# A change to a kernel

A Trainium2 kernel in raw Bass. Each change is traced through the code before it is run; then its result is given, and at the end why.

## The inputs

From the reference program:

~~~python
D_MODEL = 1024
BATCH = 1
SEQ = 256
DEPTH = 2
HEAD_DIM = 64
SWA_HEADS = 6
SWA_KV_HEADS = 2
SWA_WINDOW = 128
SWA_BLOCK = 128
SSD_HEADS = 6
SSD_HEAD_DIM = 64
SSD_D_INNER = SSD_HEADS * SSD_HEAD_DIM
SSD_GROUPS = 2
SSD_STATE = 64
SSD_CONV = 5
SSD_CHUNK = 128
DIFF_HEADS = 4
DIFF_QK_DIM = 32
DIFF_V_DIM = 2 * DIFF_QK_DIM
DIFF_Q_BLOCK = 128
N_ALIBI_HEADS = SWA_HEADS + DIFF_HEADS
A_Q_DIM = SWA_HEADS * HEAD_DIM
A_KV_DIM = SWA_KV_HEADS * HEAD_DIM
SSD_BC_DIM = SSD_GROUPS * SSD_STATE
SSD_CONV_DIM = SSD_D_INNER + 2 * SSD_BC_DIM
SSD_DT_DIM = 2 * SSD_HEADS
DIFF_QK_WIDTH = DIFF_HEADS * 2 * DIFF_QK_DIM
DIFF_V_WIDTH = DIFF_HEADS * DIFF_V_DIM
D_IN = A_Q_DIM + 2 * A_KV_DIM + SSD_D_INNER + SSD_CONV_DIM + SSD_DT_DIM + 2 * DIFF_QK_WIDTH + DIFF_V_WIDTH
D_MIX = A_Q_DIM + SSD_D_INNER + DIFF_V_WIDTH
N_EXPERT_GROUPS = 4
EXPERTS_PER_GROUP = 8
N_EXPERTS = N_EXPERT_GROUPS * EXPERTS_PER_GROUP
EXPERT_TOP_K = 2
D_FF_EXPERT = 512
NORM_EPS = 1e-6
~~~

The reference program's inputs, by name, type and shape:

~~~text
x: float32 [1, 256, 1024]
attn_norm_w: float32 [2, 1024]
w_in: float32 [2, 1024, 2444]
swa_sink: float32 [2, 6]
ssd_conv_w: float32 [2, 5, 640]
ssd_conv_b: float32 [2, 640]
ssd_dt_bias: float32 [2, 2, 6]
ssd_a_log: float32 [2, 2, 6]
ssd_d: float32 [2, 6]
ssd_norm_w: float32 [2, 384]
diff_lambda: float32 [2, 4, 32]
diff_subln_w: float32 [2, 64]
w_out: float32 [2, 1024, 1024]
ffn_norm_w: float32 [2, 1024]
w_router_group: float32 [2, 1024, 4]
b_router_group: float32 [2, 4]
w_router_expert: float32 [2, 1024, 32]
b_router_expert: float32 [2, 32]
w_gate: float32 [2, 32, 1024, 512]
w_up: float32 [2, 32, 1024, 512]
w_down: float32 [2, 32, 512, 1024]
final_norm_w: float32 [1024]
~~~

## The kernel

This version passes the check below. Parts that the changes do not touch are left out, as marked.

~~~python
import math
from contextlib import ExitStack
import concourse.bass as bass
from concourse import mybir
ALU = mybir.AluOpType
ACT = mybir.ActivationFunctionType
AX_X = mybir.AxisListType.X
F32 = mybir.dt.float32
BF16 = mybir.dt.bfloat16
I32 = mybir.dt.int32
P = 128
DEPTH, SEQ, D = 2, 256, 1024
TT = SEQ // P
KC = D // P
EPS = 1e-6
NEG = -1e30
A_H, A_KV, A_D = 6, 2, 64
REP = A_H // A_KV
WINDOW = 128
S_H, S_P, S_N, S_G, TAPS = 6, 64, 64, 2, 5
S_IN = S_H * S_P
S_REP = S_H // S_G
C_H, C_QK, C_V = 4, 32, 64
A_Q, A_K = A_H * A_D, A_KV * A_D
S_CONV = S_IN + 2 * S_G * S_N
CC = S_CONV // P
O_AQ = 0
O_AK = O_AQ + A_Q
O_AV = O_AK + A_K
O_Z = O_AV + A_K
O_XBC = O_Z + S_IN
O_DT = O_XBC + S_CONV
O_CQ = O_DT + 2 * S_H
O_CK = O_CQ + 2 * C_H * C_QK
O_CV = O_CK + 2 * C_H * C_QK
D_IN = O_CV + C_H * C_V
D_MIX = A_Q + S_IN + C_H * C_V
MC = D_MIX // P
SLOPE = [2.0 ** (-8.0 * (i + 1) / (A_H + C_H)) for i in range(A_H + C_H)]
A_SCALE, C_SCALE = A_D ** -0.5, C_QK ** -0.5
W_IN_PIECES = [(O_XBC, 512), (O_XBC + 512, O_CK - O_XBC - 512), (O_AQ, O_AV), (O_AV, O_XBC - O_AV), (O_CK, D_IN - O_CK)]
W_OUT_PIECES = [(0, 512), (512, 512)]
OUT_ROWS = MC // 2
PIECES = len(W_IN_PIECES) + len(W_OUT_PIECES)
PW = 512
NG, EPG = 4, 8
NE = NG * EPG
FF = 512
FC = FF // P
SLOTS = 32
NQ = P // SLOTS
GQ, DQ = FF // NQ, D // NQ
MORE = SEQ // SLOTS - 1
HALF = KC // 2
CHUNK = KC * PW
RING = 8
WEIGHTS = ([("in", n) for n in range(len(W_IN_PIECES))] + [("out", n) for n in range(len(W_OUT_PIECES))]
           + [(part, e) for e in range(NE) for part in ("gate", "up", "down")])
PLACE = {c: n for n, c in enumerate(WEIGHTS)}
K_AN, K_FN, K_CW, K_CB = 0, KC, 2 * KC, 2 * KC + CC * TAPS
NCOL = K_CB + CC
R_SN = 0
R_SL = R_SN + S_IN
R_D = R_SL + C_V
R_DTB = R_D + S_H
R_AL = R_DTB + 2 * S_H
R_SK = R_AL + 2 * S_H
R_LP = R_SK + A_H
R_LI = R_LP + 4 * C_QK
R_RB = R_LI + 2
NROW = R_RB + NG + NE
ORDER = """
    sq xn xT.0 xT.1 xT.2 xT.3 xT.4 xT.5 xT.6 xT.7 par xbc.0 conv.0 silu.0 xbc.1 xbc.2 conv.1 xbc.3 silu.1 conv.2
    conv.3 xbc.4 dt silu.2 conv.4 cq.0 xs.0 cq.1 aq.0 silu.3 dta aq.1 xs.1 lam silu.4 aq.2 cum ak cb.0 xdt cb.1 sc.0
    nm.0 row.0.0 row.0.1 sc.1 vz.0 nm.1 row.1.0 y.0 pT.0 row.1.1 row.2.0 row.2.1 sc.2 y.1 row.3.0 row.3.1 zs.0 sc.3
    pT.1 y.2 nm.2 vz.1 nm.3 y.3 row.4.0 row.4.1 sc.4 row.5.0 zs.1 row.5.1 ck.0 y.4 ck.1 nm.4 sc.5 pT.2 y.5 pT.3 sc.6
    cv nm.5 oa.0 ybn pT.4 pT.5 sc.7 oa.1 yT.0 sc.8 nm.6 yT.1 oa.2 sc.9 sc.10 nm.7 sc.11 pT.6 outA.0 sc.12 pT.7
    outA.1 nm.8 sc.13 od.0 od.1 nm.9 pT.8 outA.2 pT.9 od.2 od.3 ycn outA.3 cT outB.0 outB.1 outB.2
    outB.3 xc2.0 xc2.1 xc2.2 xc2.3 fT.0 fT.1 fT.2 fT.3 sq2 xn2 lg seed route rank hot ov
"""
STEPS = [(name, *map(int, index)) for name, *index in (step.split(".") for step in ORDER.split())]
ON_PE = {"xT", "xbc", "dt", "cq", "aq", "ak", "cum", "xs", "cb", "row", "sc", "y", "vz", "pT", "ck", "cv", "oa", "od",
         "yT", "cT", "outA", "outB", "fT", "lg", "seed", "rank", "ov"}
ON_DVE = {"xc2", "hot", "sq", "xn", "par", "lam", "dt", "dta", "conv", "silu", "cum", "xdt", "row", "sc", "nm", "y", "zs", "ybn", "ycn", "sq2",
          "xn2", "lg", "route", "rank", "ov"}
ON_ACT = {"sq", "xn", "par", "lam", "dta", "silu", "row", "sc", "vz", "zs", "pT", "ck", "cv", "oa", "od", "yT", "cT", "cq",
          "aq", "ak", "xs", "cb", "sq2", "xn2", "route"}
def shared(step):
    return step[0] in ("xT", "xbc", "fT")
def on(engine, step):
    if engine == "pe":
        return step[0] in ON_PE
    if shared(step):
        return (step[1] % 2 == 0) == (engine == "act")
    return step[0] in (ON_DVE if engine == "dve" else ON_ACT)
COUNT = {e: {} for e in ("pe", "act", "dve")}
for _e in COUNT:
    for _s in STEPS:
        if on(_e, _s):
            COUNT[_e][_s] = len(COUNT[_e]) + 1
FREED_BY = [("xbc", 3), ("cq", 1), ("ak",), ("vz", 1), ("cv",), ("outA", NQ - 1), ("outB", NQ - 1)]
PE_STEPS = list(COUNT["pe"])
FIRST_OUT = PE_STEPS.index(("outA", 0))
BANK, HELD = {}, {}
_last, _n = {}, 0
for _i, _s in enumerate(PE_STEPS):
    if _s[0] == "seed":
        continue
    if _s[0] in ("outA", "outB"):
        BANK[_s] = _s[1]
    elif _s[0] == "ov":
        BANK[_s] = 7
    else:
        BANK[_s] = _n % 8 if _i < FIRST_OUT else 4 + _n % 4
        _n += 1
    if BANK[_s] in _last and _s[0] != "outB":
        HELD[_s] = _last[BANK[_s]]
    _last[BANK[_s]] = _s
def reader(step):
    if shared(step):
        return "act" if step[1] % 2 == 0 else "dve"
    return "dve" if step[0] in ("dt", "cum", "sc", "y", "lg", "rank", "ov") else "act"
def build_encoder(nc, x_in, cols, rows, w_in, w_out, w_router, w_gate, w_up, w_down, final_w, out):
    with ExitStack() as ctx:
        def sem(name):
            return ctx.enter_context(nc.semaphore(name))
        base = [-(-nc.sbuf_base // 64) * 64]
        def sb(name, shape, dt=F32, at=None):
            size = math.prod(shape[1:]) * (2 if dt == BF16 else 4)
            here = at[0] if at is not None else base[0]
            t = nc.alloc_sbuf_tensor_at(name, shape, dt, offset=here)
            (at if at is not None else base)[0] = here + -(-size // 64) * 64
            return t
        x = sb("x", [P, TT, D])
        ring = sb("ring", [P, RING, CHUNK])
        wr = sb("wr", [P, KC, NG + NE])
        colp = sb("colp", [P, NCOL])
        fnk = sb("fnk", [P, KC])
        rowp = sb("rowp", [P, NROW])
        ident = sb("ident", [P, P])
        identb = sb("identb", [P, P], BF16)
        upto = sb("upto", [P, P])
        since = sb("since", [P, P])
        before = sb("before", [P, P])
        ones = sb("ones", [P, P])
        smask = sb("smask", [P, 2, P], BF16)
        dist = sb("dist", [P, TT * P + P])
        distw = sb("distw", [P, TT * P + P])
        iota = sb("iota", [P, SEQ + SLOTS])
        tie = sb("tie", [P, NE])
# ... lines 151 to 156 left out
        xdt = sb("xdt", [P, 2, TT, S_IN], at=q)
        pbuf2 = sb("pbuf2", [P, TT, SEQ], at=q)
        hT = sb("hT", [P, KC, SEQ], at=m)
        mixT = hT
        aqT = sb("aqT", [P, REP, SEQ], at=m)
        akT = sb("akT", [P, SEQ], at=m)
        cqT = sb("cqT", [P, 2, SEQ], at=m)
        ckT = sb("ckT", [P, 2, SEQ], at=m)
        q = [m[0]]
        PAD = SEQ + TAPS - 1
# ... lines 167 to 171 left out
        E = [sb(f"E{i}", [P, 3, P], at=q) for i in range(2)]
        vz = sb("vz", [P, TT, PW], at=m)
        cv = sb("cv", [P, TT, C_H * C_V], at=m)
        pbuf = [sb("pbuf0", [P, TT, SEQ], at=m), sb("pbuf1", [P, TT, SEQ], at=m), pbuf2]
        ptb = [sb(f"ptb{i}", [P, TT, SEQ], at=m) for i in range(2)]
# ... lines 177 to 181 left out
        dta = sb("dta", [P, TT, 2 * S_H], at=m)
        sp = sb("sp", [P, 4, TT * 2 * S_H], at=m)
        cum = sb("cum", [P, TT, 3, 2 * S_H], at=m)
        den = sb("den", [P, 14, TT], at=m)
        nmx = sb("nmx", [P, 3, 14, TT], at=m)
        aneg = sb("aneg", [P, 2 * S_H], at=m)
        taps = sb("taps", [P, CC * (TAPS + 1)], at=m)
        nsink = sb("nsink", [P, A_H], at=m)
        lam = sb("lam", [P, 4], at=m)
# ... lines 191 to 205 left out
        R = sb("R", [P, TT, NE], at=m2)
        W = sb("W", [P, TT, NE], at=m2)
# ... lines 208 to 227 left out
        ps = [ctx.enter_context(nc.psum_tensor(f"ps{i}", [P, 512], F32)) for i in range(8)]
        b_prep, b_gate, b_places, b_y = ps[4], ps[5], ps[6], ps[7]
        done = {e: sem(f"{e}_step_done") for e in ("pe", "act", "dve")}
# ... lines 231 to 235 left out
        M = {n: sem(n) for n in names}
        V = {n: sem("extra_" + n) for n in names}
        sums_read_dve, sums_read_act = sem("sums_read_dve"), sem("sums_read_act")
        final_act, final_dve, fw_loaded, stored = sem("final_act"), sem("final_dve"), sem("fw_loaded"), sem("stored")
        NCONST = 21
        def nth(li, who, *steps):
            return li * len(COUNT[who]) + max(COUNT[who][step] for step in steps)
        def chunk(li, part, n):
            c = li * len(WEIGHTS) + PLACE[part, n]
            return c % RING, landed[c % RING], 16 * (c // RING + 1)
        def gate_half(li, e):
            return int(chunk(li, "gate", e)[0] > chunk(li, "up", e)[0]) * GQ
        def passes_before(eng, e):
            return eng.value_load(more[0:1, NE + e:NE + e + 1], min_val=0, max_val=DEPTH * 2 * SEQ // SLOTS)
        def extra_passes(eng, e):
            return eng.value_load(more[0:1, e:e + 1], min_val=0, max_val=MORE)
        block = ctx.enter_context(nc.Block())
        @block.sync
        def _(sp_):
# ... lines 255 to 271 left out
            def wait_freed(li, part, n):
                if part in ("in", "out"):
                    step = FREED_BY[n if part == "in" else len(W_IN_PIECES) + n]
                    sp_.wait_ge(done["pe"], nth(li, "pe", step))
                else:
                    sp_.wait_ge(M["down_mm" if part == "down" else "hidden_mm"], li * NE + n + 1)
            def load_params(li):
                sp_.dma_start(colp[:, :], cols[li, :, :]).then_inc(params_ready, 16)
                sp_.dma_start(rowp[:, :], rows[li, :].partition_broadcast(P)).then_inc(params_ready, 16)
                sp_.dma_start(wr[:, :, :], w_router[li, :, :].rearrange("(k p) n -> p k n", p=P)).then_inc(params_ready, 16)
                for b in range(KC):
                    sp_.dma_start(fnk[b::KC, :], cols[li, :, K_FN + b:K_FN + b + 1].rearrange("(k a) o -> a (k o)", k=KC),
                                  allow_slow_non_contiguous=True
                                  ).then_inc(params_ready, 16)
# ... lines 286 to 308 left out
            def put(ins):
                n[0] += 1
                ins.then_inc(consts_ready, 1)
            def sync():
                pool.wait_ge(consts_ready, n[0])
# ... lines 314 to 360 left out
        def _(pe):
            mm, tr = nc.tensor.matmul, nc.tensor.transpose
            pe.wait_ge(ident_ready, 2)
            def gather(S, picks):
                for t in range(TT):
                    for j in range(NQ):
                        last = mm(b_prep[j * SLOTS:(j + 1) * SLOTS, 0:DQ], picks[:, t, :], xh[:, t, j * DQ:(j + 1) * DQ],
                                  start=(t == 0), stop=(t == TT - 1))
                last.then_inc(S["gather_mm"], 1)
            def places(S, weighted):
                for t in range(TT):
                    last = tr(b_places[:, t * P:(t + 1) * P], weighted[:, t, :], ident[:, :])
                last.then_inc(S["places_mm"], 1)
            def hidden(S, tokens, li, e):
                (a, a_signal, a_count), (b, b_signal, b_count) = chunk(li, "gate", e), chunk(li, "up", e)
                low, high = min(a, b), max(a, b)
                pe.wait_ge(a_signal, a_count)
                pe.wait_ge(b_signal, b_count)
                for k in range(KC):
                    for j in range(NQ):
                        o = k * FF + j * GQ
                        last = mm(b_gate[j * SLOTS:(j + 1) * SLOTS, 0:2 * GQ], tokens[:, k, :],
                                  ring[:, low:high + 1:high - low, o:o + GQ], start=(k == 0), stop=(k == KC - 1))
                last.then_inc(S["hidden_mm"], 1)
            def down(S, li, e):
                slot, signal, count = chunk(li, "down", e)
                pe.wait_ge(signal, count)
                for c in range(FC):
                    for j in range(NQ):
                        o = c * D + j * DQ
                        last = mm(b_y[j * SLOTS:(j + 1) * SLOTS, 0:DQ], actT[:, c * SLOTS:(c + 1) * SLOTS],
                                  ring[:, slot, o:o + DQ], start=(c == 0), stop=(c == FC - 1))
                last.then_inc(S["down_mm"], 1)
            def combine(S, places_, y):
                for t in range(TT):
                    for j in range(NQ):
                        r = slice(j * SLOTS, (j + 1) * SLOTS)
                        last = mm(ps[j][:, t * DQ:(t + 1) * DQ], places_[r, t, :], y[r, :],
                                  start=False, stop=False, skip_group_check=True)
                last.then_inc(S["combined"], 1)
            for li in range(DEPTH):
                def piece(n):
                    part = ("in", n) if n < len(W_IN_PIECES) else ("out", n - len(W_IN_PIECES))
                    slot, signal, count = chunk(li, *part)
                    pe.wait_ge(signal, count)
                    if part[0] == "out":
                        return ring[:, slot, :].rearrange("p (c n) -> p c n", c=OUT_ROWS)
                    return ring[:, slot, 0:KC * W_IN_PIECES[n][1]].rearrange("p (k n) -> p k n", k=KC)
                for s in STEPS:
                    if not on("pe", s):
                        continue
                    kind = s[0]
                    bank = ps[BANK[s]] if s in BANK else None
                    if s in HELD:
                        held = HELD[s]
                        pe.wait_ge(done[reader(held)], nth(li, reader(held), held))
                    if kind == "xT":
                        if s[1] == 0:
                            pe.wait_ge(done["act"], nth(li, "act", ("xn",)))
                            pe.wait_ge(done["dve"], nth(li, "dve", ("xn",)))
                        for t in range(TT):
                            last = tr(bank[:, t * P:(t + 1) * P], xn[:, t, s[1] * P:(s[1] + 1) * P], ident[:, :])
                    elif kind in ("xbc", "cq", "aq", "ak", "ck"):
                        if s == ("xbc", 0):
                            w = piece(0)
                            pe.wait_ge(done["act"], nth(li, "act", ("xT", KC - 2)))
                            pe.wait_ge(done["dve"], nth(li, "dve", ("xT", KC - 1)))
                        elif s == ("xbc", 4):
                            w = piece(1)
                        elif s == ("aq", 0):
                            w = piece(2)
                        elif s == ("ck", 0):
                            w = piece(4)
                        c = s[1] if len(s) > 1 else 0
                        for k in range(KC):
                            if kind == "xbc":
                                lhs = w[:, k, (c % 4) * P:(c % 4 + 1) * P]
                            elif kind == "cq":
                                o = O_CQ - (O_XBC + 512) + c * P
                                lhs = w[:, k, o:o + P]
                            elif kind == "aq":
                                lhs = w[:, k, c * P:(c + 1) * P]
                            elif kind == "ak":
                                lhs = w[:, k, O_AK:O_AK + P]
                            else:
# ... lines 446 to 464 left out
                    elif kind == "cum":
                        pe.wait_ge(consts_ready, NCONST)
                        pe.wait_ge(done["dve"], nth(li, "dve", ("dta",)))
                        for t in range(TT):
                            o = t * 4 * S_H
                            mm(bank[:, o:o + S_H], upto[:, :], dta[:, t, 0:S_H], start=True, stop=True)
                            mm(bank[:, o + S_H:o + 2 * S_H], since[:, :], dta[:, t, S_H:], start=True, stop=True)
                            last = mm(bank[:, o + 2 * S_H:o + 4 * S_H], ones[:, :], dta[:, t, :], start=True, stop=True)
                    elif kind == "xs":
                        pe.wait_ge(done["dve"], nth(li, "dve", ("silu", 2)))
                        t = s[1]
                        for c in range(S_IN // P):
                            last = tr(bank[:, c * P:(c + 1) * P], xc[:, c, t * P:(t + 1) * P], ident[:, :])
                    elif kind == "cb":
                        pe.wait_ge(done["dve"], nth(li, "dve", ("silu", 4)))
                        r = slice(s[1] * S_N, (s[1] + 1) * S_N)
                        for t in range(TT):
                            last = mm(bank[:, t * SEQ:(t + 1) * SEQ], xc[r, 3, t * P:(t + 1) * P], xc[r, 4, :],
                                      start=True, stop=True)
                    elif kind == "row":
                        _, h, d = s
                        tri = (upto, since)[d]
                        c = d * S_H + h
                        pe.wait_ge(done["dve"], nth(li, "dve", ("cum",)))
                        for o, t, masked in ((0, 0, True), (1, 1 - d, False), (2, 1, True)):
                            last = mm(bank[:, o * P:(o + 1) * P], dta[:, t, c:c + 1].broadcast_to([P, P]), tri[:, :],
                                      start=True, stop=not masked)
                            if masked:
                                last = mm(bank[:, o * P:(o + 1) * P], identb[:, :], smask[:, d, :], start=False, stop=True)
                    elif kind == "y":
                        h = s[1]
                        pe.wait_ge(done["dve"], nth(li, "dve", ("row", h, 1), ("xdt",)))
                        hs = slice(h * S_P, (h + 1) * S_P)
                        f, b = E[0], E[1]
                        for t, terms in ((0, ((f, 0, 0), (b, 0, 0), (b, 1, 1))), (1, ((f, 2, 1), (b, 2, 1), (f, 1, 0)))):
                            for n, (e, blk, src) in enumerate(terms):
                                last = mm(bank[:, t * S_P:(t + 1) * S_P], e[:, blk, :], xdt[:, 0 if e is f else 1, src, hs],
                                          start=(n == 0), stop=(n == 2))
                    elif kind == "sc":
                        u = s[1]
                        if u < A_H:
                            if u == 0:
                                pe.wait_ge(done["act"], nth(li, "act", ("ak",)))
                            r = slice((u // REP) * A_D, (u // REP + 1) * A_D)
                            ql, kr = aqT[r, u % REP, :], akT[r, :]
                        else:
                            h, mq = (u - A_H) // 2, (u - A_H) % 2
                            pe.wait_ge(done["act"], nth(li, "act", ("ck", h // 2)))
                            o = (2 * (h % 2) + mq) * C_QK
                            ql, kr = cqT[o:o + C_QK, h // 2, :], ckT[o:o + C_QK, h // 2, :]
                        for t in range(TT):
                            last = mm(bank[:, t * SEQ:(t + 1) * SEQ], ql[:, t * P:(t + 1) * P], kr, start=True, stop=True)
                    elif kind == "pT":
                        h = s[1]
                        pe.wait_ge(done["dve"], nth(li, "dve", ("nm", h)))
                        pb = pbuf[(h if h < A_H else A_H + 2 * (h - A_H)) % 3]
                        for kc in range(TT):
                            for t in range(TT):
                                last = tr(bank[:, kc * SEQ + t * P:kc * SEQ + (t + 1) * P], pb[:, t, kc * P:(kc + 1) * P],
                                          ident[:, :])
                    elif kind == "oa":
                        c = s[1]
                        pe.wait_ge(done["act"], nth(li, "act", ("pT", 2 * c + 1)))
                        for half in range(2):
                            h = 2 * c + half
                            for kc in range(TT):
                                g = h // REP
                                last = mm(bank[half * A_D:(half + 1) * A_D, 0:SEQ], vz[:, kc, g * A_D:(g + 1) * A_D],
                                          ptb[h % 2][:, kc, :], start=(kc == 0), stop=(kc == TT - 1))
                    elif kind == "od":
                        h = s[1]
                        pe.wait_ge(done["act"], nth(li, "act", ("pT", A_H + h)))
                        for t in range(TT):
                            for kc in range(TT):
                                last = mm(bank[:, t * C_V:(t + 1) * C_V], ptb[h % 2][:, kc, t * P:(t + 1) * P],
                                          cv[:, kc, h * C_V:(h + 1) * C_V], start=(kc == 0), stop=(kc == TT - 1))
                    elif kind == "yT":
                        pe.wait_ge(done["dve"], nth(li, "dve", ("ybn",)))
                        for c in range(S_IN // P):
                            last = tr(bank[:, c * P:(c + 1) * P], yb[:, s[1], c * P:(c + 1) * P], ident[:, :])
                    elif kind == "cT":
                        pe.wait_ge(done["dve"], nth(li, "dve", ("ycn",)))
                        for c in range(2):
                            for t in range(TT):
                                last = tr(bank[:, (c * TT + t) * P:(c * TT + t + 1) * P], yc[:, t, c * P:(c + 1) * P], ident[:, :])
                    elif kind in ("outA", "outB"):
                        j = s[1]
                        if s == ("outA", 0):
                            w_half = [piece(len(W_IN_PIECES)), piece(len(W_IN_PIECES) + 1)]
                            pe.wait_ge(done["act"], nth(li, "act", ("oa", 2), ("yT", 1)))
                        elif s == ("outB", 0):
                            pe.wait_ge(done["act"], nth(li, "act", ("cT",)))
                        for t in range(TT):
                            for c in range(2 * REP) if kind == "outA" else range(2 * REP, MC):
                                last = mm(bank[:, t * DQ:(t + 1) * DQ], mixT[:, c, t * P:(t + 1) * P],
                                          w_half[c // OUT_ROWS][:, c % OUT_ROWS, j * DQ:(j + 1) * DQ],
                                          start=(t == 0 and c == 0), stop=(c == MC - 1), skip_group_check=True)
                    elif kind == "fT":
                        if s[1] == 0:
# ... lines 564 to 599 left out
                places(M, Pw[0])
                pe.wait_ge(done["dve"], nth(li, "dve", ("ov",)))
                for e in range(NE):
                    n = first + e + 1
# ... lines 604 to 640 left out
        def _(act):
            A = nc.scalar.activation
            act.wait_ge(x_loaded, 16)
            def act_tanh(S, li, e, n):
                act.wait_ge(S["hidden_mm"], n)
                o = gate_half(li, e)
                A(th[:, :], b_gate[:, o:o + GQ], ACT.Tanh, scale=0.5).then_inc(S["tanh_ready"], 1)
            def y_copy(S, y, n):
                act.wait_ge(S["down_mm"], n)
                A(y[:, :], b_y[:, 0:DQ], ACT.Copy).then_inc(S["y_copied"], 1)
            def places_copy(S, to, n):
                act.wait_ge(S["places_mm"], n)
                A(to[:, :, :].rearrange("p t c -> p (t c)"), b_places[:, 0:SEQ], ACT.Copy).then_inc(S["places_copied"], 1)
            for li in range(DEPTH):
                if li > 0:
                    act.wait_ge(sums_read_dve, li)
                for s in STEPS:
# ... lines 658 to 683 left out
                    elif kind == "dta":
                        act.wait_ge(done["dve"], nth(li, "dve", ("dt",)))
                        last = A(sp[:, 2, :], sp[:, 1, :], ACT.Exp)
                    elif kind == "xT":
# ... lines 688 to 692 left out
                    elif kind == "silu":
                        act.wait_ge(done["dve"], nth(li, "dve", ("conv", s[1])))
                        if s[1] > 0:
                            act.wait_ge(done["dve"], nth(li, "dve", ("silu", s[1] - 1)))
                        last = A(tmp[:, 0:SEQ], xc[:, s[1], :], ACT.Tanh)
                    elif kind == "cq":
# ... lines 699 to 705 left out
                    elif kind == "cb":
                        last = A(CBs[:, s[1], :, :].rearrange("p a b -> p (a b)"), bank[:, :], ACT.Copy)
                    elif kind == "xs":
                        last = A(xtok[:, s[1], :], bank[:, 0:S_IN], ACT.Copy)
                    elif kind == "vz":
                        last = A(vz[:, s[1], :], bank[:, :], ACT.Copy)
                    elif kind == "cv":
                        last = A(cv[:, :, :].rearrange("p t n -> p (t n)"), bank[:, :], ACT.Copy)
                    elif kind == "zs":
                        act.wait_ge(done["dve"], nth(li, "dve", ("silu", 4))) if s[1] == 0 else act.wait_ge(done["dve"], nth(li, "dve", ("zs", 0)))
                        last = A(tmp[:, :], vz[:, s[1], A_K:], ACT.Tanh, scale=0.5)
                    elif kind == "row":
                        _, h, d = s
                        c = d * S_H + h
                        act.wait_ge(done["dve"], nth(li, "dve", ("cum",)))
                        if h == 0 and d == 0:
                            act.wait_ge(done["pe"], nth(li, "pe", ("xs", 1)))
                        if h > 0:
                            act.wait_ge(done["pe"], nth(li, "pe", ("y", h - 1)))
                        A(E[d][:, 0, :], bank[:, 0:P], ACT.Exp, bias=cum[:, 0, 0, c:c + 1])
                        A(E[d][:, 1, :], bank[:, P:2 * P], ACT.Exp, bias=cum[:, d, 2, c:c + 1])
                        last = A(E[d][:, 2, :], bank[:, 2 * P:3 * P], ACT.Exp, bias=cum[:, 1, 0, c:c + 1])
                    elif kind == "sc":
                        u = s[1]
                        act.wait_ge(done["dve"], nth(li, "dve", ("sc", u)))
                        pb = pbuf[u % 3]
                        for t in range(TT):
                            last = A(pb[:, t, :], pb[:, t, :], ACT.Exp, bias=nmx[:, 1, u, t:t + 1],
                                     scale=A_SCALE if u < A_H else C_SCALE, accum_out=den[:, u, t:t + 1])
                        if u < A_H:
                            last = A(nmx[:, 2, u, :], nmx[:, 1, u, :], ACT.Exp, bias=rowp[:, R_SK + u:R_SK + u + 1])
                    elif kind == "pT":
                        h = s[1]
                        if h >= 2:
                            if h < A_H:
                                act.wait_ge(done["pe"], nth(li, "pe", ("oa", h // 2 - 1)))
                            elif h < A_H + 2:
                                act.wait_ge(done["pe"], nth(li, "pe", ("oa", 2)))
                            else:
                                act.wait_ge(done["pe"], nth(li, "pe", ("od", h - A_H - 2)))
                        last = A(ptb[h % 2][:, :, :].rearrange("p a b -> p (a b)"), bank[:, :], ACT.Copy)
                    elif kind == "oa":
                        act.wait_ge(done["pe"], nth(li, "pe", ("cv",)))
                        last = A(mixT[:, s[1], :], bank[:, 0:SEQ], ACT.Copy)
                    elif kind == "od":
                        last = A(yc[:, :, s[1] * C_V:(s[1] + 1) * C_V],
                                 bank[:, 0:TT * C_V].rearrange("p (t v) -> p t v", t=TT), ACT.Copy)
                    elif kind == "yT":
                        last = A(mixT[:, REP:2 * REP, s[1] * P:(s[1] + 1) * P],
                                 bank[:, 0:S_IN].rearrange("p (c t) -> p c t", c=S_IN // P), ACT.Copy)
                    elif kind == "cT":
                        last = A(mixT[:, 2 * REP:MC, :].rearrange("p c t -> p (c t)"), bank[:, :], ACT.Copy)
                    elif kind == "fT":
                        for a in range(2):
                            k = 2 * s[1] + a
                            last = A(hT2[:, k, :], bank[:, a * SEQ:(a + 1) * SEQ], ACT.Copy, scale=fnk[:, k:k + 1])
                    elif kind == "route":
                        act.wait_ge(done["dve"], nth(li, "dve", ("lg",)))
                        A(ga[:, 3, :, :], ga[:, 0, :, :], ACT.Exp)
                        last = A(gs[:, 5, :], gs[:, 4, :], ACT.Exp)
                    last.then_inc(done["act"], 1)
                first = li * NE
                places_copy(M, PwT[0], first + 1)
                act.wait_ge(done["dve"], nth(li, "dve", ("ov",)))
                for e in range(NE):
                    n = first + e + 1
# ... lines 772 to 791 left out
        def _(dve):
# ... lines 793 to 810 left out
            def prep(picks, weighted, rank0, e, S):
                both = [P, TT, SLOTS]
                v.tensor_tensor(picks[:, :, :], rank0.unsqueeze(1).broadcast_to(both),
                                R[:, :, e:e + 1].broadcast_to(both), ALU.is_equal).then_inc(S["prep_ready"], 1)
                dve.drain()
                four = [P, TT, NQ, SLOTS]
                return v.tensor_tensor(weighted[:, :, :].rearrange("p t (j s) -> p t j s", j=NQ),
                                       picks[:, :, :].unsqueeze(2).broadcast_to(four),
                                       W[:, :, e:e + 1].unsqueeze(3).broadcast_to(four), ALU.mult).then_inc(S["prep_ready"], 1)
            def activate(S, li, e, n):
                dve.wait_ge(S["tanh_ready"], n)
                o = gate_half(li, e)
                v.scalar_tensor_tensor(gu[:, :], th[:, :], 1.0, b_gate[:, o:o + GQ], ALU.add, ALU.mult)
                dve.drain()
                v.scalar_tensor_tensor(actv[:, :], gu[:, :], 0.5, b_gate[:, GQ - o:2 * GQ - o], ALU.mult, ALU.mult)
                dve.drain()
                v.transpose(actT[:, :].rearrange("p (c s) -> p c s", c=FC), actv[:, :].rearrange("p (q c) -> p c q", c=FC)
                            ).then_inc(S["actT_ready"], 1)
            def tokens_ready(S, to, n):
                dve.wait_ge(S["gather_mm"], n)
                v.transpose(xraw[:, :, :], b_prep[:, 0:DQ].rearrange("p (q k) -> p k q", k=KC))
                dve.drain()
                v.tensor_tensor(to[:, :, :], xraw[:, :, :], fnw[:, :].unsqueeze(2).broadcast_to([P, KC, SLOTS]), ALU.mult
                                ).then_inc(S["xg_ready"], 1)
            for li in range(DEPTH):
                if li > 0:
                    dve.wait_ge(sums_read_act, li)
                for s in STEPS:
# ... lines 839 to 858 left out
                    elif kind == "xc2":
                        j = s[1]
                        cs = slice(j * DQ, (j + 1) * DQ)
                        dve.wait_ge(done["pe"], nth(li, "pe", ("outB", j)))
                        last = v.tensor_tensor(xh[:, :, cs], ps[j][:, :].rearrange("p (t c) -> p t c", t=TT), x[:, :, cs], ALU.add)
                    elif kind == "xn":
# ... lines 865 to 893 left out
                    elif kind == "conv":
                        c = s[1]
                        dve.wait_ge(done["act" if c % 2 == 0 else "dve"], nth(li, "act" if c % 2 == 0 else "dve", ("xbc", c)))
                        k, kb = c * TAPS, CC * TAPS + c
                        v.tensor_scalar(xc[:, c, :], xpad[:, c, 0:SEQ], taps[:, k:k + 1], taps[:, kb:kb + 1], ALU.mult, ALU.add)
# ... lines 899 to 910 left out
                    elif kind == "lam":
                        dve.wait_ge(done["act"], nth(li, "act", ("lam",)))
                        last = v.tensor_scalar(lam[:, 0:1], lam[:, 3:4], lam[:, 2:3], rowp[:, R_LI:R_LI + 1],
                                    ALU.subtract, ALU.subtract)
                    elif kind == "dta":
                        dve.wait_ge(done["act"], nth(li, "act", ("dta",)))
                        n = 2 * S_H
                        z, a, u, c = (sp[:, i, :] for i in range(4))
# ... lines 919 to 939 left out
                    elif kind == "cum":
# ... lines 941 to 945 left out
                        last = v.tensor_tensor(cum[:, :, 2, :], cum[:, :, 1, :], cum[:, :, 0, :], ALU.add)
                    elif kind == "xdt":
                        dve.wait_ge(done["act"], nth(li, "act", ("xs", 1)))
                        for d in range(2):
                            for t in range(TT):
                                last = v.tensor_tensor(
                                    xdt[:, d, t, :].rearrange("p (h i) -> p h i", h=S_H),
                                    xtok[:, t, :].rearrange("p (h i) -> p h i", h=S_H),
                                    dts[:, t, d * S_H:(d + 1) * S_H].unsqueeze(2).broadcast_to([P, S_H, S_P]), ALU.mult)
                    elif kind == "row":
                        dve.wait_ge(done["act"], nth(li, "act", s))
                        _, h, d = s
                        g = h // S_REP
                        if h == 0 and d == 0:
                            dve.wait_ge(done["act"], nth(li, "act", ("cb", 1)))
                        e, cb = E[d], CBs[:, g, :, :]
                        ef = e[:, :, :].rearrange("p b t -> p (b t)")
                        if d == 0:
                            v.tensor_tensor(ef[:, 0:SEQ], ef[:, 0:SEQ], cb[:, 0, :], ALU.mult)
                            last = v.tensor_tensor(ef[:, SEQ:], ef[:, SEQ:], cb[:, 1, P:], ALU.mult)
                        else:
                            v.tensor_tensor(ef[:, 0:P], ef[:, 0:P], cb[:, 0, 0:P], ALU.mult)
                            last = v.tensor_tensor(ef[:, P:], ef[:, P:], cb[:, 1, :], ALU.mult)
                    elif kind == "y":
                        h = s[1]
                        hs = slice(h * S_P, (h + 1) * S_P)
                        last = v.scalar_tensor_tensor(yb[:, :, hs], xtok[:, :, hs], rowp[:, R_D + h:R_D + h + 1],
                                                      bank[:, 0:TT * S_P].rearrange("p (t i) -> p t i", t=TT), ALU.mult, ALU.add)
                    elif kind == "sc":
                        u = s[1]
                        if u >= 3:
                            w = u - 3
                            if w < A_H:
                                dve.wait_ge(done["pe"], nth(li, "pe", ("pT", w)))
                            elif (w - A_H) % 2 == 0:
                                dve.wait_ge(done["pe"], nth(li, "pe", ("pT", A_H + (w - A_H) // 2)))
                        pb = pbuf[u % 3]
                        table, slope = ((distw, SLOPE[u] / A_SCALE) if u < A_H
                                        else (dist, SLOPE[A_H + (u - A_H) // 2] / C_SCALE))
                        for t in range(TT):
                            o = P * (1 - t)
                            v.scalar_tensor_tensor(pb[:, t, :], table[:, o:o + SEQ], slope, bank[:, t * SEQ:(t + 1) * SEQ],
                                                   ALU.mult, ALU.add)
                        dve.drain()
                        v.reduce_max(nmx[:, 0, u, :], pb[:, :, :], AX_X)
                        if u < A_H:
                            dve.drain()
                            last = v.tensor_scalar(nmx[:, 1, u, :], nmx[:, 0, u, :], -A_SCALE, nsink[:, u:u + 1],
                                                   ALU.mult, ALU.min)
                        else:
                            dve.drain()
                            last = v.tensor_scalar(nmx[:, 1, u, :], nmx[:, 0, u, :], -C_SCALE, None, ALU.mult)
                    elif kind == "nm":
                        h = s[1]
                        if h < A_H:
                            u = h
                            dve.wait_ge(done["act"], nth(li, "act", ("sc", u)))
                            v.tensor_tensor(den[:, u, :], den[:, u, :], nmx[:, 2, u, :], ALU.add)
                            dve.drain()
                            v.reciprocal(den[:, u, :], den[:, u, :])
# ... lines 1006 to 1008 left out
                        else:
                            u = A_H + 2 * (h - A_H)
                            dve.wait_ge(done["act"], nth(li, "act", ("sc", u + 1)))
                            p0, p1 = pbuf[u % 3], pbuf[(u + 1) % 3]
                            v.reciprocal(den[:, u:u + 2, :], den[:, u:u + 2, :])
                            dve.drain()
                            v.tensor_scalar(den[:, u + 1, :], den[:, u + 1, :], lam[:, 0:1], None, ALU.mult)
                            for t in range(TT):
                                v.tensor_scalar(p0[:, t, :], p0[:, t, :], den[:, u, t:t + 1], None, ALU.mult)
                            dve.drain()
                            for t in range(TT):
                                last = v.scalar_tensor_tensor(p0[:, t, :], p1[:, t, :], den[:, u + 1, t:t + 1], p0[:, t, :],
                                                              ALU.mult, ALU.add)
                    elif kind == "ybn":
                        v.scalar_tensor_tensor(yb[:, :, :], yb[:, :, :], 0.5, vz[:, :, A_K:], ALU.mult, ALU.mult)
                        for t in range(TT):
# ... lines 1025 to 1032 left out
                    elif kind == "ycn":
                        dve.wait_ge(done["act"], nth(li, "act", ("od", C_H - 1)))
                        n = TT * C_H
                        ycf = yc[:, :, :].rearrange("p t (h i) -> p (t h) i", h=C_H)
# ... lines 1037 to 1050 left out
                    elif kind == "lg":
# ... lines 1052 to 1055 left out
                        L, Eq = lgt[:, :, 0:NG], lgt[:, :, NG:]
                        def first_of(one_hot, vals, top, score, key, k):
                            dve.drain()
                            v.tensor_tensor(score, vals, top.unsqueeze(2).broadcast_to([P, TT, k]), ALU.is_equal)
                            dve.drain()
                            v.tensor_tensor(score, score, tie[:, 0:k].unsqueeze(1).broadcast_to([P, TT, k]), ALU.mult)
                            dve.drain()
                            v.reduce_max(key, score, AX_X)
                            dve.drain()
                            return v.tensor_tensor(one_hot, score, key.unsqueeze(2).broadcast_to([P, TT, k]), ALU.is_equal)
# ... lines 1066 to 1154 left out
def kernel(**inputs):
# ... lines 1156 to 1164 left out
    lam = np.array([[li, 1.0 - li] for li in lambda_init], dtype=np.float32)
# ... lines 1166 to 1170 left out
    aq = w_in[:, :, O_AQ:O_AK].reshape(DEPTH, D, A_KV, REP, A_D).transpose(0, 1, 3, 2, 4).reshape(DEPTH, D, A_Q)
# ... lines 1172 to 1176 left out
    for name, v in given.items():
        v = np.ascontiguousarray(v)
        arrays[f"in_{name}"] = v
        args.append(nc.dram_tensor(f"in_{name}", v.shape, mybir.dt.from_np(v.dtype), kind="ExternalInput").ap())
    args.append(nc.dram_tensor("out", (1, SEQ, D), F32, kind="ExternalOutput").ap())
# ... lines 1182 to 1184 left out
~~~

## The check

Each version is built for the chip and then run in the instruction-level simulator with its race detector on. The run must end, and the outputs must be finite and agree with the reference within bounds. A version can fail by a data race, a semaphore race, a deadlock, NaN or inf, wrong values, a read of memory that it has not written, or a refusal by the build. The simulator fills memory that was never written with NaN and refuses most reads of bytes that still belong to an earlier tile.

## Change 1, to the kernel above

~~~diff
--- before.py
+++ after.py
@@ -71,15 +71,15 @@
 NROW = R_RB + NG + NE
 ORDER = """
     sq xn xT.0 xT.1 xT.2 xT.3 xT.4 xT.5 xT.6 xT.7 par xbc.0 conv.0 silu.0 xbc.1 xbc.2 conv.1 xbc.3 silu.1 conv.2
-    conv.3 xbc.4 dt silu.2 conv.4 cq.0 xs.0 cq.1 aq.0 silu.3 dta aq.1 xs.1 lam silu.4 aq.2 cum ak cb.0 xdt cb.1 sc.0
-    nm.0 row.0.0 row.0.1 sc.1 vz.0 nm.1 row.1.0 y.0 pT.0 row.1.1 row.2.0 row.2.1 sc.2 y.1 row.3.0 row.3.1 zs.0 sc.3
-    pT.1 y.2 nm.2 vz.1 nm.3 y.3 row.4.0 row.4.1 sc.4 row.5.0 zs.1 row.5.1 ck.0 y.4 ck.1 nm.4 sc.5 pT.2 y.5 pT.3 sc.6
-    cv nm.5 oa.0 ybn pT.4 pT.5 sc.7 oa.1 yT.0 sc.8 nm.6 yT.1 oa.2 sc.9 sc.10 nm.7 sc.11 pT.6 outA.0 sc.12 pT.7
+    conv.3 xbc.4 dt silu.2 conv.4 cq.0 xs.0 cq.1 aq.0 silu.3 dta aq.1 xs.1 lam silu.4 aq.2 cum ak cb.0 xdt cb.1 aS.0 sc.0
+    nm.0 row.0.0 row.0.1 sc.1 vz.0 nm.1 row.1.0 y.0 pT.0 row.1.1 row.2.0 row.2.1 aS.1 sc.2 y.1 row.3.0 row.3.1 zs.0 sc.3
+    pT.1 y.2 nm.2 vz.1 nm.3 y.3 row.4.0 row.4.1 aS.2 sc.4 row.5.0 zs.1 row.5.1 ck.0 y.4 ck.1 nm.4 sc.5 pT.2 y.5 pT.3 cS.0 sc.6
+    cv nm.5 oa.0 ybn pT.4 pT.5 sc.7 oa.1 yT.0 sc.8 nm.6 yT.1 oa.2 pT.6 cS.1 sc.9 sc.10 nm.7 sc.11 outA.0 sc.12 pT.7
     outA.1 nm.8 sc.13 od.0 od.1 nm.9 pT.8 outA.2 pT.9 od.2 od.3 ycn outA.3 cT outB.0 outB.1 outB.2
     outB.3 xc2.0 xc2.1 xc2.2 xc2.3 fT.0 fT.1 fT.2 fT.3 sq2 xn2 lg seed route rank hot ov
 """
 STEPS = [(name, *map(int, index)) for name, *index in (step.split(".") for step in ORDER.split())]
-ON_PE = {"xT", "xbc", "dt", "cq", "aq", "ak", "cum", "xs", "cb", "row", "sc", "y", "vz", "pT", "ck", "cv", "oa", "od",
+ON_PE = {"xT", "xbc", "dt", "cq", "aq", "ak", "cum", "xs", "cb", "row", "aS", "cS", "y", "vz", "pT", "ck", "cv", "oa", "od",
          "yT", "cT", "outA", "outB", "fT", "lg", "seed", "rank", "ov"}
 ON_DVE = {"xc2", "hot", "sq", "xn", "par", "lam", "dt", "dta", "conv", "silu", "cum", "xdt", "row", "sc", "nm", "y", "zs", "ybn", "ycn", "sq2",
           "xn2", "lg", "route", "rank", "ov"}
@@ -99,27 +99,36 @@
         if on(_e, _s):
             COUNT[_e][_s] = len(COUNT[_e]) + 1
 FREED_BY = [("xbc", 3), ("cq", 1), ("ak",), ("vz", 1), ("cv",), ("outA", NQ - 1), ("outB", NQ - 1)]
-PE_STEPS = list(COUNT["pe"])
-FIRST_OUT = PE_STEPS.index(("outA", 0))
-BANK, HELD = {}, {}
-_last, _n = {}, 0
-for _i, _s in enumerate(PE_STEPS):
-    if _s[0] == "seed":
-        continue
-    if _s[0] in ("outA", "outB"):
-        BANK[_s] = _s[1]
-    elif _s[0] == "ov":
-        BANK[_s] = 7
-    else:
-        BANK[_s] = _n % 8 if _i < FIRST_OUT else 4 + _n % 4
-        _n += 1
-    if BANK[_s] in _last and _s[0] != "outB":
-        HELD[_s] = _last[BANK[_s]]
-    _last[BANK[_s]] = _s
 def reader(step):
     if shared(step):
         return "act" if step[1] % 2 == 0 else "dve"
     return "dve" if step[0] in ("dt", "cum", "sc", "y", "lg", "rank", "ov") else "act"
+PE_STEPS = list(COUNT["pe"])
+FIRST_OUT = PE_STEPS.index(("outA", 0))
+AT = {step: i for i, step in enumerate(STEPS)}
+HEAD = [i % A_KV * REP + i // A_KV for i in range(A_H)]
+def tenants(step):
+    if step[0] == "aS":
+        return [("sc", A_KV * step[1] + i) for i in range(A_KV)]
+    if step[0] == "cS":
+        return [("sc", A_H + 4 * step[1] + i) for i in range(4)]
+    return [step]
+BANK, HELD = {}, {}
+_held_by = {}
+for _i, _s in enumerate(PE_STEPS):
+    if _s[0] == "seed":
+        continue
+    for _t in tenants(_s):
+        if _s[0] in ("outA", "outB"):
+            _b = _s[1]
+        elif _s[0] == "ov":
+            _b = 7
+        else:
+            _b = min(range(0 if _i < FIRST_OUT else 4, 8), key=lambda k: (AT[_held_by[k]] if k in _held_by else -1, k))
+        BANK[_t] = _b
+        if _b in _held_by and _s[0] != "outB":
+            HELD.setdefault(_s, []).append(_held_by[_b])
+        _held_by[_b] = _t
 def build_encoder(nc, x_in, cols, rows, w_in, w_out, w_router, w_gate, w_up, w_down, final_w, out):
     with ExitStack() as ctx:
         def sem(name):
@@ -411,8 +420,7 @@
                         continue
                     kind = s[0]
                     bank = ps[BANK[s]] if s in BANK else None
-                    if s in HELD:
-                        held = HELD[s]
+                    for held in HELD.get(s, ()):
                         pe.wait_ge(done[reader(held)], nth(li, reader(held), held))
                     if kind == "xT":
                         if s[1] == 0:
@@ -500,20 +508,21 @@
                             for n, (e, blk, src) in enumerate(terms):
                                 last = mm(bank[:, t * S_P:(t + 1) * S_P], e[:, blk, :], xdt[:, 0 if e is f else 1, src, hs],
                                           start=(n == 0), stop=(n == 2))
-                    elif kind == "sc":
-                        u = s[1]
-                        if u < A_H:
-                            if u == 0:
-                                pe.wait_ge(done["act"], nth(li, "act", ("ak",)))
-                            r = slice((u // REP) * A_D, (u // REP + 1) * A_D)
-                            ql, kr = aqT[r, u % REP, :], akT[r, :]
-                        else:
-                            h, mq = (u - A_H) // 2, (u - A_H) % 2
-                            pe.wait_ge(done["act"], nth(li, "act", ("ck", h // 2)))
-                            o = (2 * (h % 2) + mq) * C_QK
-                            ql, kr = cqT[o:o + C_QK, h // 2, :], ckT[o:o + C_QK, h // 2, :]
-                        for t in range(TT):
-                            last = mm(bank[:, t * SEQ:(t + 1) * SEQ], ql[:, t * P:(t + 1) * P], kr, start=True, stop=True)
+                    elif kind == "aS":
+                        if s[1] == 0:
+                            pe.wait_ge(done["act"], nth(li, "act", ("ak",)))
+                        for t in range(TT):
+                            for g in range(A_KV):
+                                r = slice(g * A_D, (g + 1) * A_D)
+                                last = mm(ps[BANK["sc", A_KV * s[1] + g]][:, t * SEQ:(t + 1) * SEQ],
+                                          aqT[r, s[1], t * P:(t + 1) * P], akT[r, :], start=True, stop=True)
+                    elif kind == "cS":
+                        pe.wait_ge(done["act"], nth(li, "act", ("ck", s[1])))
+                        for t in range(TT):
+                            for i in range(4):
+                                r = slice(i * C_QK, (i + 1) * C_QK)
+                                last = mm(ps[BANK["sc", A_H + 4 * s[1] + i]][:, t * SEQ:(t + 1) * SEQ],
+                                          cqT[r, s[1], t * P:(t + 1) * P], ckT[r, s[1], :], start=True, stop=True)
                     elif kind == "pT":
                         h = s[1]
                         pe.wait_ge(done["dve"], nth(li, "dve", ("nm", h)))
@@ -525,12 +534,11 @@
                     elif kind == "oa":
                         c = s[1]
                         pe.wait_ge(done["act"], nth(li, "act", ("pT", 2 * c + 1)))
-                        for half in range(2):
-                            h = 2 * c + half
+                        for g in range(A_KV):
+                            half = HEAD[A_KV * c + g] % 2
                             for kc in range(TT):
-                                g = h // REP
                                 last = mm(bank[half * A_D:(half + 1) * A_D, 0:SEQ], vz[:, kc, g * A_D:(g + 1) * A_D],
-                                          ptb[h % 2][:, kc, :], start=(kc == 0), stop=(kc == TT - 1))
+                                          ptb[g][:, kc, :], start=(kc == 0), stop=(kc == TT - 1))
                     elif kind == "od":
                         h = s[1]
                         pe.wait_ge(done["act"], nth(li, "act", ("pT", A_H + h)))
@@ -733,7 +741,7 @@
                             last = A(pb[:, t, :], pb[:, t, :], ACT.Exp, bias=nmx[:, 1, u, t:t + 1],
                                      scale=A_SCALE if u < A_H else C_SCALE, accum_out=den[:, u, t:t + 1])
                         if u < A_H:
-                            last = A(nmx[:, 2, u, :], nmx[:, 1, u, :], ACT.Exp, bias=rowp[:, R_SK + u:R_SK + u + 1])
+                            last = A(nmx[:, 2, u, :], nmx[:, 1, u, :], ACT.Exp, bias=rowp[:, R_SK + HEAD[u]:R_SK + HEAD[u] + 1])
                     elif kind == "pT":
                         h = s[1]
                         if h >= 2:
@@ -746,7 +754,9 @@
                         last = A(ptb[h % 2][:, :, :].rearrange("p a b -> p (a b)"), bank[:, :], ACT.Copy)
                     elif kind == "oa":
                         act.wait_ge(done["pe"], nth(li, "pe", ("cv",)))
-                        last = A(mixT[:, s[1], :], bank[:, 0:SEQ], ACT.Copy)
+                        for h in HEAD[A_KV * s[1]:A_KV * s[1] + A_KV]:
+                            half = slice(h % 2 * A_D, (h % 2 + 1) * A_D)
+                            last = A(mixT[half, h // 2, :], bank[half, 0:SEQ], ACT.Copy)
                     elif kind == "od":
                         last = A(yc[:, :, s[1] * C_V:(s[1] + 1) * C_V],
                                  bank[:, 0:TT * C_V].rearrange("p (t v) -> p t v", t=TT), ACT.Copy)
@@ -973,6 +983,7 @@
                                                       bank[:, 0:TT * S_P].rearrange("p (t i) -> p t i", t=TT), ALU.mult, ALU.add)
                     elif kind == "sc":
                         u = s[1]
+                        dve.wait_ge(done["pe"], nth(li, "pe", ("aS", u // A_KV) if u < A_H else ("cS", (u - A_H) // 4)))
                         if u >= 3:
                             w = u - 3
                             if w < A_H:
@@ -980,7 +991,7 @@
                             elif (w - A_H) % 2 == 0:
                                 dve.wait_ge(done["pe"], nth(li, "pe", ("pT", A_H + (w - A_H) // 2)))
                         pb = pbuf[u % 3]
-                        table, slope = ((distw, SLOPE[u] / A_SCALE) if u < A_H
+                        table, slope = ((distw, SLOPE[HEAD[u]] / A_SCALE) if u < A_H
                                         else (dist, SLOPE[A_H + (u - A_H) // 2] / C_SCALE))
                         for t in range(TT):
                             o = P * (1 - t)
@@ -990,7 +1001,7 @@
                         v.reduce_max(nmx[:, 0, u, :], pb[:, :, :], AX_X)
                         if u < A_H:
                             dve.drain()
-                            last = v.tensor_scalar(nmx[:, 1, u, :], nmx[:, 0, u, :], -A_SCALE, nsink[:, u:u + 1],
+                            last = v.tensor_scalar(nmx[:, 1, u, :], nmx[:, 0, u, :], -A_SCALE, nsink[:, HEAD[u]:HEAD[u] + 1],
                                                    ALU.mult, ALU.min)
                         else:
                             dve.drain()
~~~

### Trace

**Step 1. The diff, hunk by hunk.**
- `ORDER`: adds `aS.0` to `aS.2`, `cS.0` and `cS.1`; moves `pT.6` before `cS.1`.
- `ON_PE`: `sc` leaves, `aS` and `cS` enter.
- Bank table: `_n % 8` becomes a pick of the bank with the oldest `AT`; `HELD` holds lists; `HEAD` and `tenants` are new.
- PE hold: one wait per entry of `HELD`.
- PE scores: `aS` fills 2 banks, `cS` fills 4.
- PE `oa`: half from `HEAD`, operand `ptb[g]`.
- ACT `sc`: sink column by `HEAD[u]`. ACT `oa`: two half-partition copies into `mixT`.
- DVE `sc`: wait on `aS`/`cS`; slope and `nsink` by `HEAD[u]`.

**Step 2. Head order.** `HEAD = [i % 2 * 3 + i // 2]` gives 0, 3, 1, 4, 2, 5. `aS.c` writes `("sc", 2c + g)` from `aqT[r, c]` and rows of group g, which is head 3g + c. That equals `HEAD[2c + g]`: u=0 is head 0, u=3 is head 4, u=5 is head 5. Slope, sink and `nsink` use the same index, so the scores match.

**Step 3. `oa` layout.** c=0: heads 0 and 3, halves 0 and 1. c=1: heads 1 and 4, halves 1 and 0. c=2: heads 2 and 5, halves 0 and 1. The halves never coincide. `ptb[g]` equals `ptb[u % 2]` for u = 2c + g. ACT sends head 3 to `mixT[64:128, 1]` and head 4 to `mixT[0:64, 2]`. The six heads fill chunks 0 to 2 once each, before the `outA` wait on `("oa", 2)`.

**Step 4. Who waits for scores on DVE?** `sc` is no longer a PE step, so a PE count for it does not exist. The added `dve.wait_ge(done["pe"], ... ("aS", u // A_KV) ... ("cS", (u - A_H) // 4))` names u=5 → `aS.2`, u=9 → `cS.0`, u=13 → `cS.1`. `BANK` has the key `("sc", u)` through `tenants`. The generic start of the DVE step is left out.

**Step 5. Row tiles and banks.** `aS` uses row starts 0 and 64; `cS` uses 0, 32, 64 and 96. The Trainium skill's PSUM page says different row tiles must not write one bank and quadrant at once. Do tenants of one step receive distinct banks? Each pick sets `_held_by[_b] = _t` with a position later than the current step, so it is not oldest for the next tenant. The table below gives distinct banks.

**Step 6. Bank table, first part.** `xT.0` to `xT.7` take 0 to 7. Then `xbc.0` to `xbc.4` take 0 to 4, `dt` 5, `cq.0` 6, `xs.0` 7, `cq.1` 0, `aq.0` 1, `aq.1` 2, `xs.1` 3, `aq.2` 4, `cum` 5, `ak` 6, `cb.0` 7, `cb.1` 0. `aS.0`: `sc.0` 1, `sc.1` 2. `row.0.0` 3, `row.0.1` 4, `vz.0` 5, `row.1.0` 6, `y.0` 7, `pT.0` 0, `row.1.1` 1, `row.2.0` 3, `row.2.1` 4. `aS.1`: `sc.2` 2, `sc.3` 5.

**Step 7. Middle part.** `y.1` 6, `row.3.0` 7, `row.3.1` 0, `pT.1` 1, `y.2` 3, `vz.1` 4, `y.3` 2, `row.4.0` 6, `row.4.1` 7. `aS.2`: `sc.4` 0, `sc.5` 5, the latter held by `sc.3`. DVE `sc.3` needs `pT.0`, which PE issues before `aS.2`, so that hold closes. `row.5.0` 1, `row.5.1` 3, `ck.0` 4, `y.4` 2, `ck.1` 6, `pT.2` 7, `y.5` 0, `pT.3` 1.

**Step 8. `cS.0` and after.** Oldest now: 3 (`row.5.1`), 4 (`ck.0`), 2 (`y.4`), 6 (`ck.1`), 5 (`sc.5`), 7 (`pT.2`), 0 (`y.5`), 1 (`pT.3`). `cS.0` gives `sc.6` 3, `sc.7` 4, `sc.8` 2, `sc.9` 6. Its holds are ACT `row.5.1`, `ck.0`, `ck.1` and DVE `y.4`, all before `sc.5` in their streams. `cv` takes 5, held by DVE `sc.5`. That DVE step waits for PE `pT.2`, already behind, so `cv` proceeds. `oa.0` then takes the oldest bank, 7, last held by `pT.2`.

**Step 9. Is that hold satisfiable?** `reader(("pT", 2))` is "act", so PE before `oa.0` executes `pe.wait_ge(done["act"], nth(0, "act", ("pT", 2)))`. On ACT, `pT.2` has h=2 and meets `act.wait_ge(done["pe"], nth(li, "pe", ("oa", h // 2 - 1)))`, which is `("oa", 0)`. That wait precedes the copy to `ptb[0]` and its increment. PE's count for `oa.0` comes only after `oa.0` itself. Each waits for the other in layer 0.

**Step 10. Could the hand count be off by a bank?** A count without bank numbers settles it. After `pT.2`, the allocations before `oa.0` are `y.5`, `pT.3`, four tenants of `cS.0` and `cv`: seven. At `pT.2` every other bank's holder, `sc.5` included, stands earlier in `STEPS`. The seven picks therefore use up the seven other banks, and the eighth, `oa.0`, must take that of `pT.2`. Formerly only `y.5`, `pT.3`, `sc.6` and `cv` lay between, so `oa.0` reused the bank of `y.4`, whose reader is DVE.

**Step 11. Can another increment free the counters?** The printed step increment is one `last.then_inc(done["act"], 1)` per ACT step in stream order. ACT stands at `pT.2`, so later ACT steps cannot raise the count. PE is likewise stopped. DVE increments `done["dve"]`, which neither wait reads.

**Step 12. Remaining places.** `cS.1` takes `sc.10` 4, `sc.11` 3, `sc.12` 5, `sc.13` 2. `outA.2` is then held by DVE `sc.13`, which needs `pT.8`; PE issues `pT.8` first. `outA.3` is held by `sc.11`, which needs `pT.7`, also earlier. `pT.6` now precedes `cS.1`, so the DVE wait of `sc.9` on `pT.6` is reachable. These close, but execution does not reach them.

**Step 13. Weighing.** The index maps and operands agree, and the score banks are distinct. The cycle between PE `oa.0` and ACT `pT.2` is fixed by the bank table and holds on every schedule. The forecast is a deadlock in the first layer, found by the build or the simulator.

Verdict before the run: it deadlocks (chance of passing: 3 in 100).

### Result

The version deadlocked.

~~~text
DeadlockException: Deadlock detected!
simulate(): machine quiescent with 8 timeline(s) still parked — deadlock:
  Core 0: ACT waits for PE, PE waits for ACT.
  The program has branches, so an instruction said to be still to come may never run.
  Core 0: ACT is stuck at I-14118 (Activation, kernel.py:754): pe_step_done (Sem100) is 56 and must be >= 57. PE I-1039 (Matmult, kernel.py:540) would add 1, but comes 4 instructions after I-1035, where PE is stuck; 121 more instructions would add to it.
  Core 0: PE is stuck at I-1035 (EventSemaphore, just before kernel.py:540): act_step_done (Sem101) is 53 and must be >= 54. ACT I-14118 (Activation, kernel.py:754) would add 1, but ACT is stuck at it; 116 more instructions would add to it.
  Core 0: PL is stuck at I-23167 (EventSemaphore, just after kernel.py:366): barrier_Pool_Activation_PE_DVE_SP_gather (Sem96) is 0 and must be >= 4. ACT I-23158 (Drain, just after kernel.py:800) would add 1, but comes 1560 instructions after I-14118, where ACT is stuck; 3 more instructions would add to it.
  Core 0: DVE is stuck at I-17891 (TensorScalarPtr, kernel.py:998): pe_step_done (Sem100) is 56 and must be >= 58. PE I-1039 (Matmult, kernel.py:540) would add 1, but comes 4 instructions after I-1035, where PE is stuck; 121 more instructions would add to it.
  Core 0: SP is stuck at I-174 (DMACopy, kernel.py:280): pe_step_done (Sem100) is 56 and must be >= 76. PE I-1039 (Matmult, kernel.py:540) would add 1, but 
~~~

## Trying a fix

Steps 9 and 10 found this. ACT I-14118 is `pT.2`, needing PE count 57 from `oa.0`; PE at I-1035, before `oa.0`, needs ACT count 54 from `pT.2`. A repair must allocate `oa.0` before `cS.0` consumes four banks, which preserves the grouped score matmuls.

~~~diff
--- before.py
+++ after.py
@@ -74,6 +74,6 @@
     conv.3 xbc.4 dt silu.2 conv.4 cq.0 xs.0 cq.1 aq.0 silu.3 dta aq.1 xs.1 lam silu.4 aq.2 cum ak cb.0 xdt cb.1 aS.0 sc.0
     nm.0 row.0.0 row.0.1 sc.1 vz.0 nm.1 row.1.0 y.0 pT.0 row.1.1 row.2.0 row.2.1 aS.1 sc.2 y.1 row.3.0 row.3.1 zs.0 sc.3
-    pT.1 y.2 nm.2 vz.1 nm.3 y.3 row.4.0 row.4.1 aS.2 sc.4 row.5.0 zs.1 row.5.1 ck.0 y.4 ck.1 nm.4 sc.5 pT.2 y.5 pT.3 cS.0 sc.6
-    cv nm.5 oa.0 ybn pT.4 pT.5 sc.7 oa.1 yT.0 sc.8 nm.6 yT.1 oa.2 pT.6 cS.1 sc.9 sc.10 nm.7 sc.11 outA.0 sc.12 pT.7
+    pT.1 y.2 nm.2 vz.1 nm.3 y.3 row.4.0 row.4.1 aS.2 sc.4 row.5.0 zs.1 row.5.1 ck.0 y.4 ck.1 nm.4 sc.5 pT.2 y.5 pT.3 oa.0 cS.0 sc.6
+    cv nm.5 ybn pT.4 pT.5 sc.7 oa.1 yT.0 sc.8 nm.6 yT.1 oa.2 pT.6 cS.1 sc.9 sc.10 nm.7 sc.11 outA.0 sc.12 pT.7
     outA.1 nm.8 sc.13 od.0 od.1 nm.9 pT.8 outA.2 pT.9 od.2 od.3 ycn outA.3 cT outB.0 outB.1 outB.2
     outB.3 xc2.0 xc2.1 xc2.2 xc2.3 fT.0 fT.1 fT.2 fT.3 sq2 xn2 lg seed route rank hot ov
~~~

`oa.0` takes bank 3 from `row.5.1`, so ACT `pT.2` can proceed. `cS.0` then takes 4, 2, 6 and 5, and `cv` takes 7. ACT `oa.0` waits for PE `cv`, whose holds all stand earlier on ACT or DVE. Later, `cS.1` takes 2, 3, 4 and 6, and `pT.7`, `od.1`, `pT.8` and `pT.9` have reachable holders. The remaining risk is a left-out expert step that relied on the old banks: `rank` now takes 5 instead of 7. Chance of passing: 83 in 100.

The patched version passed the check.

The run confirms that moving `oa.0` removes the cycle; no run on a chip was made. It cures the fault: the picker gives `oa.0` bank 3, whose hold is on ACT `row.5.1`, a step before `pT.2` in the ACT stream, and the lines that make the holds are unchanged. PE can no longer start `cS.0` before `oa.0`. "must allocate `oa.0` before `cS.0`" is too strong: between `cS.0` and `cv`, `oa.0` would get bank 5, held by DVE `sc.5`, the hold that `cv` passed in the failing version. "instead of 7" holds for the kernel before change 1; the failing table gives `rank` 6. The `rank` risk was a guess at left-out lines.

## Why change 1 failed

The deciding rule comes from the code: each engine's waits and increments run in its own order, so a bank must not be held by a tenant whose reader waits, directly or through other steps, for the step that wants the bank. The key `AT[_held_by[k]]` sees only a tenant's place in `STEPS`. Before the change, `_n % 8` gave `oa.0` the bank of `y.4`, read by DVE. A chip would hang too, since the waits can never be met; not run.

The trace in hindsight. The forecast of a deadlock was right. Steps 8 and 9 decided it, and step 10 confirmed it by a count of seven allocations. The bank table recounts the same from `xT.0` to `cS.1`, and so does the old bank of `y.4`. Step 4 rested on the left-out start of the DVE step, which the outcome did not need. The patched version settles the doubts about head order, half-partition copies and score waits for the check. Its order gives `sc.10`, `sc.12` and `sc.13` other banks, so of the banks that step 12 gives to the tenants of `cS.1` only that of `sc.11` is tested by it.

To carry over. When a bank picker replaces a fixed rotation, check for each reused bank whether the old tenant's reader waits, directly, through its own stream or through another engine, for the step that wants the bank. A tenant's place in the step list is not the moment at which its bank becomes free.
